# A change to a kernel

A Trainium2 kernel in Tile for eight cores. Each change is traced through the code before it is run; then its result is given, and at the end why.

## The inputs

From the reference program:

~~~python
D_MODEL = 2048
BATCH = 1
SEQ = 256
DEPTH = 1
CONV_WIDTH = D_MODEL // 2
DW_CONV_SIZE = 31
SG_WIDTH = D_MODEL // 2
SG_CHUNK = 128
SG_GROUPS = 8
SG_GROUP_DIM = SG_WIDTH // SG_GROUPS
N_HEADS = D_MODEL // 128
N_KV_GROUPS = 4
HEADS_PER_GROUP = N_HEADS // N_KV_GROUPS
HEAD_DIM = D_MODEL // 32
CMP_BLOCK = 32
CMP_STRIDE = 16
CMP_HIDDEN = 4 * HEAD_DIM
SLC_BLOCK = 64
SLC_TOP_N = 16
WINDOW = 512
NSA_Q_BLOCK = 64
D_FF = 5632
FFN_CONV_SIZE = 3
A_IN = 2 * CONV_WIDTH
B_IN = 2 * SG_WIDTH
Q_IN = N_HEADS * HEAD_DIM
KV_IN = 6 * N_KV_GROUPS * HEAD_DIM
NSA_GATE_IN = 3 * N_HEADS
MERGE_IN = 3 * D_MODEL
N_IN = A_IN + B_IN + Q_IN + KV_IN + NSA_GATE_IN + MERGE_IN
EPS = 1e-6
NEG = -1e30
FORCE = 1e4
kernel_name = "hybrid_conformer_gmlp_nsa_block"
~~~

The reference program's inputs, by name, type and shape, before any split over the cores:

~~~text
x: bfloat16 [1, 256, 2048]
norm_mix_pre: bfloat16 [1, 2048]
norm_mix_post: bfloat16 [1, 2048]
norm_ffn_pre: bfloat16 [1, 2048]
norm_ffn_post: bfloat16 [1, 2048]
w_in: bfloat16 [1, 2048, 12848]
conv_a_w: bfloat16 [1, 31, 1024]
conv_a_b: bfloat16 [1, 1024]
ln_a_g: bfloat16 [1, 1024]
ln_a_b: bfloat16 [1, 1024]
w_a_out: bfloat16 [1, 1024, 2048]
ln_b_g: bfloat16 [1, 1024]
ln_b_b: bfloat16 [1, 1024]
sg_w: bfloat16 [1, 8, 128, 128]
sg_b: bfloat16 [1, 8, 128]
w_b_out: bfloat16 [1, 1024, 2048]
cmp_pe_k: bfloat16 [1, 32, 64]
cmp_w1_k: bfloat16 [1, 32, 64, 256]
cmp_w2_k: bfloat16 [1, 256, 64]
cmp_pe_v: bfloat16 [1, 32, 64]
cmp_w1_v: bfloat16 [1, 32, 64, 256]
cmp_w2_v: bfloat16 [1, 256, 64]
w_c_out: bfloat16 [1, 1024, 2048]
w_o: bfloat16 [1, 2048, 2048]
w_up: bfloat16 [1, 2048, 11264]
ffn_conv_w: bfloat16 [1, 3, 11264]
ffn_conv_b: bfloat16 [1, 11264]
w_down: bfloat16 [1, 5632, 2048]
~~~

## The kernel

This version passes the check below. Parts that the changes do not touch are left out, as marked.

~~~python
import concourse.bass as bass
import concourse.tile as tile
from concourse import mybir
BF = mybir.dt.bfloat16
F32 = mybir.dt.float32
I32 = mybir.dt.int32
ACTF = mybir.ActivationFunctionType
ALU = mybir.AluOpType
AX = mybir.AxisListType
ET = mybir.EngineType
GR = [list(range(8))]
C8 = ("core_a", "core_b", "hbm")
EPS = 1e-6
def input_shard_spec():
    return {
        "w_a_out": (None, None, C8),
        "w_b_out": (None, None, C8),
        "w_c_out": (None, None, C8),
        "w_o": (None, C8, None),
        "w_down": (None, None, C8),
        "sg_w": (None, C8, None, None),
        "sg_b": (None, C8, None),
# ... lines 23 to 34 left out
def kernel(tc, ins, outs):
    nc = tc.nc
    out = outs[0]
    V, S, G, T, SY = nc.vector, nc.scalar, nc.gpsimd, nc.tensor, nc.sync
# ... lines 39 to 43 left out
    with tc.sbuf_pool(name="keep", bufs=1) as P, tc.psum_pool(name="ps", bufs=1) as PS:
        def kt(shape, dt, name):
            return P.tile(shape, dt, name=name)
        def b8(name):
            return P.tile([128, 4096], BF, name=name, tag="b8", bufs=5)
        def psA(shape, dt=F32):
            return PS.tile(shape, dt, name="psA", tag="psA", bufs=4)
        def psB(shape, dt=F32):
            return PS.tile(shape, dt, name="psB", tag="psB", bufs=2)
        def psC(shape, dt=F32):
            return PS.tile(shape, dt, name="psC", tag="psC", bufs=2)
# ... lines 55 to 86 left out
        PRM = kt([128, 35], F32, "PRM")
        fw = [kt([4, 704], BF, f"fw{h}") for h in range(2)]
        FPR = kt([128, 11, 4], F32, "FPR")
        xoT = kt([128, 16, 32], F32, "xoT")
        pbc = kt([128, 256], BF, "pbc")
        gt = kt([128, 3, 2, 256], BF, "gt")
        mg = [kt([128, 2, 128], BF, f"mg{i}") for i in range(2)]
        hist = kt([128, 11, 2], F32, "hist")
        corr = kt([128, 11, 2], F32, "corr")
        def preload(f):
            S.activation(dum[:], epsc[:], f)
        def warm(n):
            p = psC([128, 128])
            for _ in range(n):
                T.matmul(p[:], ones[:], ones[:], start=True, stop=True)
        big = []
        DEPTH = 3
        def ld(o, i, throttle=True):
            d = SY.dma_start(out=o, in_=i)
            if throttle:
                if len(big) >= DEPTH:
                    tc.add_manual_dep(d.ins, big[-DEPTH].ins.name, mybir.DependencyInfo(mybir.DependencyClass.Sync, mybir.DependencyReason.DATA))
                big.append(d)
            return d
        def hold(load, after):
            tc.add_manual_dep(load.ins, after.ins.name, mybir.DependencyInfo(mybir.DependencyClass.Sync, mybir.DependencyReason.DATA))
        EA = tc.sbuf_pool(name="early", bufs=1)
        E = EA.__enter__()
        def et(shape, dt, name):
            return E.tile(shape, dt, name=name)
        MS = tc.manual_schedule()
        with MS, tc.collective(replica_groups=GR, shared_outs=[t[:] for t in shared], sems=30) as cc:
            sem_i = [0]
            def bcast(dst, src, pat, acquire, a2a=False, **kx):
                s = cc.sems[sem_i[0]]
                sem_i[0] += 1
                kw = dict(rearrange=pat) if a2a else dict(repeat=pat)
                inc = cc.remote_dma_broadcast_einops(dst, src, remote_sem=s, **kw, **kx)
                cc.wait_inc(s, inc, acquire=[acquire])
            AGP = "R p f -> S p R f"
# ... lines 127 to 141 left out
            for i in range(2):
                ld(xt[i], x[i * 128:(i + 1) * 128, :], False)
            def colload(t, t0, c0, n, parts=2):
                r = 16 // parts
                for h in range(parts):
                    ld(t[:, h * r:(h + 1) * r, t0:t0 + n], w_in[h * r * 128:(h + 1) * r * 128, bass.ds(c0, n)].rearrange("(k p) c -> p k c", p=128))
                    for _ in range(2):
                        if tiny:
                            ld(*tiny.pop(0), False)
            def w4(name):
                return et([128, 16, 128], BF, name)
# ... lines 153 to 164 left out
            def gload(j):
                t = b8(f"wM{j}")[:].rearrange("p (a b) -> p a b", b=256)
                for h in range(2):
                    d = ld(t[:, 8 * h:8 * h + 8], w_in[1024 * h:1024 * h + 1024, bass.ds(pid * 256 + 6704 + 2048 * j, 256)].rearrange("(k p) c -> p k c", p=128))
                    if j == 0 and h == 0:
                        wM_first.append(d)
                wM[j] = t
# ... lines 172 to 198 left out
            NP = 12
            DV = 14
# ... lines 201 to 209 left out
            S.activation(rst[:, 1, 1:2], ss[:, 2:3], ACTF.Sqrt, scale=1.0 / 2048, bias=epsc[:])
            wb = lambda a, n: PW0[:, a:a + n].unsqueeze(2).broadcast_to([128, n, 128])
            def xnorm(i, h):
                V.tensor_scalar(xn[i][:, 1024 * h:1024 * h + 1024], xt[i][:, 1024 * h:1024 * h + 1024], rst[:, i, 2:3], None, ALU.mult)
            def xtr(i, h):
                pts = []
                for u in range(2):
                    pt = psA([128, 4, 128], BF)
                    for k in range(4):
                        q = 8 * h + 4 * u + k
                        T.transpose(pt[:, k, :], xn[i][:, q * 128:(q + 1) * 128], ident[:])
                    pts.append(pt)
                return pts
            def xev(pt, i, q, eng):
                if eng == "v":
                    V.tensor_tensor(xT[:, q:q + 4, 128 * i:128 * i + 128], pt[:], wb(q, 4), ALU.mult)
                else:
                    for k in range(4):
                        S.activation(xT[:, q + k, 128 * i:128 * i + 128], pt[:, k, :], ACTF.Copy, scale=PW0[:, q + k:q + k + 1])
# ... lines 229 to 271 left out
            def mmT(ps, w, n=16):
                for k in range(n):
                    T.matmul(ps, w(k), xT[:, k, :], start=(k == 0), stop=(k == n - 1))
            def gate_mm(j, i, cs=(0, 1), pg=None, ks=(0, 16)):
                pg = pg or psA([128, 2, 128])
                for c in cs:
                    for k in range(*ks):
                        T.matmul(pg[:, c, :], wM[j][:, k, 128 * c:128 * c + 128], xT[:, k, 128 * i:128 * i + 128], start=(k == 0), stop=(k == 15))
                return j, i, cs, pg
            def gate_ev(j, i, cs, pg):
                c0, c1 = cs[0], cs[-1] + 1
                S.activation(gt[:, j, c0:c1, 128 * i:128 * i + 128], pg[:, c0:c1, :], ACTF.Tanh, scale=0.5)
            def gates(j, i, cs=(0, 1)):
                gate_ev(*gate_mm(j, i, cs))
# ... lines 286 to 290 left out
            S.activation(tg[:], pa[1][:], ACTF.Tanh, scale=0.5)
            mmT(pa[0][:], lambda k: wA[:, k, :])
            hA = et([128, 286], BF, "hA")
            V.memset(hA[:, 0:30], 0.0)
            V.scalar_tensor_tensor(hA[:, 30:286], tg[:], 1.0, pa[0][:], ALU.add, ALU.mult)
            cacc = [et([128, 256], F32, f"cacc{q}") for q in range(2)]
            def vtaps(a, b):
                for k in range(a, b):
                    c = cacc[k % 2]
                    if k < 2:
                        V.tensor_scalar(c[:], hA[:, k:k + 256], hpr[:, k:k + 1], None, ALU.mult)
                    else:
                        V.scalar_tensor_tensor(c[:], hA[:, k:k + 256], hpr[:, k:k + 1], c[:], ALU.mult, ALU.add)
            vtaps(0, 5)
            pc = psA([64, 256])
            mmT(pc[:], lambda k: wC[:, k, :])
            sC = et([64, 8, 4, 15], BF, "sC")
            cv = pc[0:64, :].rearrange("p (n q l) -> p q l n", q=4, l=4)
# ... lines 309 to 311 left out
            for i in range(2):
                for t, fill in ((cmb, -1e30), (cm01, 0.0)):
                    if i == 0:
                        G.memset(t[:], 0.0 if fill else 1.0)
                    G.affine_select(out=t[:, 2 * i:2 * i + 2, :], in_=t[:, 2 * i:2 * i + 2, :], pattern=[[0, 2], [-16, 15]], compare_op=ALU.is_ge, fill=fill, base=128 * i - 31, channel_multiplier=1)
            vtaps(5, 9)
            pp = psC([128, 35], BF)
            T.transpose(pp[:], prow[:], ident[0:35, 0:35])
            V.tensor_copy(PRM[:], pp[:])
            pw = lambda a, n=1: PRM[:, a:a + n]
            hgb = et([128, 2], F32, "hgb")
            V.tensor_scalar(hgb[:], pw(33, 2), 0.5, None, ALU.mult)
            png = psC([128, 2, 48])
            for i in range(2):
                for j in range(2):
                    T.matmul(png[:, i, :], xow[:, j, 128 * i:128 * i + 128], wN[:, j, :], start=(j == 0), stop=(j == 1))
            pkv = psA([128, 256])
            mmT(pkv[:], lambda k: wKV[:, k, :])
            kvs = et([128, 256], BF, "kvs")
            S.copy(kvs[:], pkv[:])
# ... lines 332 to 335 left out
            vtaps(9, DV)
            V.scalar_tensor_tensor(cacc[0][:], cacc[0][:], pw(32), cacc[1][:], ALU.add, ALU.add)
            prw = psC([128, 384])
            T.matmul(prw[:], ones[0:1, :], brow[:], start=True, stop=True)
# ... lines 340 to 395 left out
            for q in range(2):
                d = ld(wo[:, :, 1024 * q:1024 * q + 1024], ins["w_o"][0, :, 1024 * q:1024 * q + 1024].rearrange("(k p) c -> p k c", p=128))
                wo_ld = d if q == 0 else wo_ld
            pu = psA([128, 256])
            mmT(pu[:], lambda k: wU[:, k, :])
            gu = et([128, 256], F32, "gu")
            S.activation(gu[:], pu[:], ACTF.Gelu)
            preload(ACTF.Exp)
            R = et([128, 2, 2, 2], F32, "R")
            V.tensor_reduce(R[:].rearrange("p s b i -> p (s b i)"), stg[:].rearrange("p r f -> p f r"), AX.X, ALU.add)
            V.tensor_scalar(R[:], R[:], 1.0 / 1024, None, ALU.mult)
            vA = et([128, 2, 2], F32, "vA")
            V.scalar_tensor_tensor(vA[:], R[:, 0], -1.0, R[:, 0], ALU.mult, ALU.mult)
            V.scalar_tensor_tensor(vA[:], vA[:], EPS, R[:, 1], ALU.add, ALU.add)
            rm = et([128, 2, 2, 2], F32, "rm")
            nh = et([128, 1], F32, "nh")
            V.memset(nh[:], -0.5)
            G.tensor_tensor(rm[:, 0], vA[:], nh[:].unsqueeze(2).broadcast_to([128, 2, 2]), ALU.pow)
            V.scalar_tensor_tensor(rm[:, 1], R[:, 0], -1.0, rm[:, 0], ALU.mult, ALU.mult)
            S.activation(ngt[:], ngt[:], ACTF.Tanh, scale=0.5)
            V.tensor_scalar(ngt[:], ngt[:], 1.0, 0.5, ALU.add, ALU.mult)
            qs = et([128, 256], BF, "qs")
            qx = et([128, 256], BF, "qx")
            pq = psA([128, 256])
            mmT(pq[:], lambda k: wQ[:, k, :])
            S.mul(qs[:], pq[:], 0.125)
            for h in range(2):
                S.copy(qx[64 * h:64 * h + 64, :], qs[64 - 64 * h:128 - 64 * h, :])
            qd = lambda h, b: (qs if h == b else qx)[64 * b:64 * b + 64, :]
            rs = et([128, 2, 4], F32, "rs")
            nm = et([128, 2, 4], F32, "nm")
            cf = et([128, 2, 4], F32, "cf")
            pr = [et([128, 4, 128 * (i + 1)], BF, f"pr{i}") for i in range(2)]
            pT = [et([128, 4, i + 1, 128], BF, f"pT{i}") for i in range(2)]
            def scores(i, b):
                n = 128 * (i + 1)
                sc = psB([128, 2, n])
                T.matmul(sc[:, :, n - 128:n], ident[:], maskb[:].unsqueeze(1).broadcast_to([128, 2, 128]), start=True, stop=False)
                for h in range(2):
                    for z in range(i + 1):
                        T.matmul(sc[:, h, 128 * z:128 * z + 128], qd(h, b)[:, 128 * i:128 * i + 128], kk[64 * b:64 * b + 64, 128 * z:128 * z + 128], start=False, stop=(h == 1 and z == i))
                V.tensor_reduce(nm[:, i, 2 * b:2 * b + 2], sc[:], AX.X, ALU.max, negate=True)
                for h in range(2):
                    u = 2 * b + h
                    S.activation(pr[i][:, u, :], sc[:, h, :], ACTF.Exp, bias=nm[:, i, u:u + 1], accum_out=rs[:, i, u:u + 1])
            def pscale(i):
                V.reciprocal(cf[:, i, :], rs[:, i, :])
                yield
                V.tensor_tensor(cf[:, i, :].rearrange("p (b h) -> p b h", b=2), cf[:, i, :].rearrange("p (b h) -> p b h", b=2), ngt[:, i, :].rearrange("p (h g) -> p g h", h=2)[:, 1:3, :], ALU.mult)
                yield
                for u in range(4):
                    V.tensor_scalar(pr[i][:, u, :], pr[i][:, u, :], cf[:, i, u:u + 1], None, ALU.mult)
                    yield
            def ptrans(i):
                ptp = psC([128, 4, i + 1, 128], BF)
                for u in range(4):
                    for z in range(i + 1):
                        T.transpose(ptp[:, u, z, :], pr[i][:, u, 128 * z:128 * z + 128], ident[:])
                (V.tensor_copy if i == 0 else S.copy)(pT[i][:], ptp[:])
            pvt = psC([128, 2, 128], BF)
            for z in range(2):
                T.transpose(pvt[:, z, :], vT[:, 128 * z:128 * z + 128], ident[:])
            pb = psA([128, 2, 2, 128])
            for s in range(2):
                for i in range(2):
                    T.matmul(pb[:, s, i, :], rm[:, s, 0, i:i + 1].broadcast_to([128, 128]), identf[:], start=True, stop=True)
            vh = et([128, 2, 128], F32, "vh")
            vb = et([128, 2, 128], BF, "vb")
            for i in range(2):
                G.tensor_scalar(vh[:, i, :], gv[:, i, :], rm[:, 0, 1, i:i + 1], rm[:, 1, 1, i:i + 1], ALU.mult, ALU.add)
            G.tensor_tensor(vh[:], vh[:], gbc.unsqueeze(1).broadcast_to([128, 2, 128]), ALU.mult)
            G.tensor_tensor(vb[:], vh[:], bbc.unsqueeze(1).broadcast_to([128, 2, 128]), ALU.add)
            hz = et([128, 4, 15], F32, "hz")
            V.tensor_reduce(hz[:].rearrange("p a n -> p (a n)"), rcH[:].rearrange("p r f -> p f r"), AX.X, ALU.add)
            th = et([128, 4, 15], F32, "th")
            S.activation(th[:], hz[:], ACTF.Tanh, scale=0.5)
            vt = et([128, 2, 128], BF, "vt")
            V.tensor_copy(vt[:], pvt[:])
            yc = et([128, 256], F32, "yc")
            V.tensor_tensor(yc[:], yy[:, 0, :], pb[:, 0].rearrange("p a b -> p (a b)"), ALU.mult)
            V.tensor_scalar(th[:], th[:], 1.0, 0.5, ALU.add, ALU.mult)
            V.tensor_tensor(yc[:], yc[:], pb[:, 1].rearrange("p a b -> p (a b)"), ALU.add)
            hs = et([128, 4, 15], F32, "hs")
            V.tensor_tensor(hs[:], th[:], hz[:], ALU.mult)
            tA = et([128, 256], F32, "tA")
            S.activation(tA[:], yc[:], ACTF.Tanh, scale=hgb[:, 0:1], bias=hgb[:, 1:2])
            ya = et([128, 256], F32, "ya")
            G.tensor_scalar(ya[:], yc[:], hgb[:, 0:1], hgb[:, 1:2], ALU.mult, ALU.add)
            scores(0, 0)
            hh = et([128, 4, 15], BF, "hh")
            V.tensor_copy(hh[:], hs[:])
            hl = et([128, 2, 15], BF, "hl")
            V.tensor_tensor(hl[:], hs[:, 0:2], hh[:, 0:2], ALU.subtract)
            scores(0, 1)
            ptw = psC([128, 128], BF)
            T.transpose(ptw[:], sgw[:], ident[:])
            sgT = et([128, 128], BF, "sgT")
            V.tensor_tensor(sgT[:], ptw[:], mask01[:], ALU.mult)
            g00 = gate_mm(0, 0, (0,))
            pkc = psC([64, 15])
            for t in range(2):
                for z, h_ in enumerate((hh, hl)):
                    T.matmul(pkc[:], w2[:, 0, t, :], h_[:, t, :], start=(t == 0 and z == 0), stop=(t == 1 and z == 1))
            pvc = psC([15, 64])
            for t in range(2):
                T.matmul(pvc[:], hh[:, 2 + t, :], w2[:, 1, t, :], start=(t == 0), stop=(t == 1))
            kcs = et([64, 1], F32, "kcs")
            V.tensor_reduce(kcs[:], pkc[:], AX.X, ALU.add)
            V.tensor_scalar(kcs[:], kcs[:], 1.0 / 15, None, ALU.mult)
            kc = et([64, 15], BF, "kc")
            V.tensor_scalar(kc[:], pkc[:], kcs[:], None, ALU.subtract)
            vc = et([15, 64], BF, "vc")
            S.copy(vc[:], pvc[:])
            gate_mm(0, 0, (1,), g00[3])
            aact = et([128, 256], BF, "aact")
            V.scalar_tensor_tensor(aact[:], tA[:], 1.0, ya[:], ALU.add, ALU.mult)
            bcast(Ag[:], aact[:], AGP, Ag[:])
            scc = psC([128, 2, 2, 15])
            for i in range(2):
                for h in range(2):
                    T.matmul(scc[:, i, h, :], qd(h, 0)[:, 128 * i:128 * i + 128], kc[:], start=True, stop=True)
            gate_ev(0, 0, (0, 1), g00[3])
            s1 = et([128, 4, 15], F32, "s1")
            m1 = et([128, 4], F32, "m1")
            e1 = et([128, 4, 15], F32, "e1")
            pcm = et([128, 4, 15], BF, "pcm")
            p0, p1 = pscale(0), pscale(1)
            nxt = lambda p: next(p, None)
            nxt(p0)
            V.tensor_tensor(s1[:], scc[:].rearrange("p i h n -> p (i h) n"), cmb[:], ALU.add)
            nxt(p0)
            V.tensor_reduce(m1[:], s1[:], AX.X, ALU.max)
            nxt(p0)
            V.tensor_tensor(s1[:], s1[:], m1[:].unsqueeze(2).broadcast_to([128, 4, 15]), ALU.subtract)
            S.activation(e1[:], s1[:], ACTF.Exp)
            for _ in range(4):
                nxt(p0)
            scores(1, 0)
            V.tensor_tensor(e1[:], e1[:], cm01[:], ALU.mult)
            V.tensor_reduce(m1[:], e1[:], AX.X, ALU.add)
            scores(1, 1)
            V.tensor_scalar(m1[:], m1[:], 1e-30, None, ALU.max)
            pf = psA([128, 2, 128])
            for i in range(2):
                T.matmul(pf[:, i, :], vb[:, i, :], sgT[:], start=True, stop=True)
            fs = et([128, 2, 128], F32, "fs")
            bact = et([128, 256], BF, "bact")
            gates(1, 0, (0,))
            V.reciprocal(m1[:], m1[:])
            V.tensor_tensor(m1[:].rearrange("p (i h) -> p i h", i=2), m1[:].rearrange("p (i h) -> p i h", i=2), ngt[:].rearrange("p i (h g) -> p i g h", h=2)[:, :, 0, :], ALU.mult)
            V.tensor_tensor(pcm[:], e1[:], m1[:].unsqueeze(2).broadcast_to([128, 4, 15]), ALU.mult)
            V.tensor_tensor(fs[:], pf[:], sgb.unsqueeze(1).broadcast_to([128, 2, 128]), ALU.add)
            V.tensor_tensor(bact[:], fs[:].rearrange("p a b -> p (a b)"), gu[:], ALU.mult)
            bcast(Bg[:], bact[:], AGP, Bg[:])
            ptrans(0)
            for _ in range(7):
                nxt(p1)
            gates(1, 0, (1,))
            ptc = psC([15, 4, 128], BF)
            for u in range(4):
                T.transpose(ptc[:, u, :], pcm[:, u, :], ident[:])
            pTc = et([15, 4, 128], BF, "pTc")
            V.tensor_copy(pTc[:], ptc[:])
            gates(0, 1, (0,))
            ptrans(1)
            gates(2, 0)
            po = psA([128, 256])
            for i in range(2):
                for h in range(2):
                    o = po[64 * h:64 * h + 64, 128 * i:128 * i + 128]
                    for b in range(2):
                        for z in range(i + 1):
                            T.matmul(o, vt[:, z, 64 * b:64 * b + 64], pT[i][:, 2 * b + h, z, :], start=(b == 0 and z == 0), stop=False)
                    T.matmul(o, vc[:], pTc[:, 2 * i + h, :], start=False, stop=True)
            oT = et([128, 256], BF, "oT")
            o_done = S.copy(oT[:], po[:])
            hold(wo_ld, o_done)
            bcast(Cg[:], oT[:], AGP, Cg[:])
            EA.__exit__(None, None, None)
            LA = tc.sbuf_pool(name="late", bufs=1, reuse_waits="tile")
            L = LA.__enter__()
            def lt(shape, dt, name, **k):
                return L.tile(shape, dt, name=name, **k)
            small = []
            xob = b8("xo")
            xo = xob[0:32, 0:2048]
            for i in range(2):
                small.append((xo[16 * i:16 * i + 16, :], x[bass.ds(pid * 16 + 128 * i, 16), :]))
            for h in range(2):
                small.append((fw[h][0:3, :], ins["ffn_conv_w"][0, :, bass.ds(pid * 704 + 5632 * h, 704)]))
                small.append((fw[h][3:4, :], ins["ffn_conv_b"][:, bass.ds(pid * 704 + 5632 * h, 704)]))
            small.append((pbc[:], ins["norm_ffn_post"][0].partition_broadcast(128)))
            wu = lt([128, 16, 1408], BF, "wu")
            wul = {}
            for tag, c0, o0, n, parts in (("ga", 0, 0, 448, 4), ("va", 5632, 768, 384, 4), ("gb", 448, 448, 256, 2), ("vb", 5632 + 384, 1152, 256, 2), ("vm", 5632 + 640, 704, 64, 1)):
                r = 16 // parts
                for q in range(parts):
                    wul[tag, q] = ld(wu[:, r * q:r * q + r, o0:o0 + n], w_up[128 * r * q:128 * r * (q + 1), bass.ds(pid * 704 + c0, n)].rearrange("(k p) c -> p k c", p=128))
                    if (tag, q) == ("ga", 1):
                        for _ in range(6):
                            ld(*small.pop(0), False)
                    elif tag == "va" and small:
                        ld(*small.pop(0), False)
            hold(wul["ga", 0], o_done)
            GI = {"a": 0, "b": 1, "c": 2}
            G_ = {"a": Ag, "b": Bg, "c": Cg}
            def branch_mm(i, n):
                p = psA([128, 2, 128])
                for c in range(2):
                    for k in range(8):
                        T.matmul(p[:, c, :], wxo[n][:, k, 128 * c:128 * c + 128], G_[n][:, k, 128 * i:128 * i + 128], start=(k == 0), stop=(k == 7))
                return p
            def branch_ev(i, n, p):
                m = lt([128, 2, 128], F32, f"m{n}", tag=f"m{n}", bufs=2)
                V.scalar_tensor_tensor(m[:], gt[:, GI[n], :, 128 * i:128 * i + 128], 1.0, p[:], ALU.add, ALU.mult)
                return m
            def branch_out(i, n):
                return branch_ev(i, n, branch_mm(i, n))
            sndb = b8("snd")
            snd = [sndb[:, 2048 * i:2048 * i + 2048].rearrange("p (s j t) -> p s j t", s=8, t=16) for i in range(2)]
            def wo_ev(i, jq, p):
                dst = snd[i][:, :, 4 * jq:4 * jq + 4, :].rearrange("p s j t -> p j s t")
                src = p[:].rearrange("p j (s t) -> p j s t", s=8)
                if jq % 2 == 0:
                    return S.mul(dst, src, 0.5)
                else:
                    return V.tensor_scalar(dst, src, 0.5, None, ALU.mult)
            def wo_all(i, before):
                pw1 = [psA([128, 4, 128]) for _ in range(4)]
                for c in range(2):
                    before(c)
                    for jq in range(4):
                        for jj in range(4):
                            j = 4 * jq + jj
                            T.matmul(pw1[jq][:, jj, :], wo[:, c, 128 * j:128 * j + 128], mg[i][:, c, :], start=(c == 0 and jj == 0), stop=(c == 1 and jj == 3))
                for jq in range(4):
                    e = wo_ev(i, jq, pw1[jq])
                return e
            def wo_first():
                for jq in range(4):
                    p = psA([128, 4, 128])
                    for jj in range(4):
                        j = 4 * jq + jj
                        for k in range(2):
                            T.matmul(p[:, jj, :], wo[:, k, 128 * j:128 * j + 128], mg[0][:, k, :], start=(k == 0), stop=(k == 1))
                    e = wo_ev(0, jq, p)
                return e
            def wo_send(i):
                bcast(rcv[i][:], snd[i].rearrange("p s j t -> p s (j t)"), A2P, rcv[i][:], a2a=True)
            bc16 = lambda a: a.unsqueeze(2).broadcast_to([128, 16, 16])
            bcj = lambda a: a.unsqueeze(1).broadcast_to([128, 16, 16])
            st = [dict() for _ in range(2)]
            def sum_mm(i):
                st[i]["mx"] = mx = psB([128, 16, 16])
                for r in range(8):
                    T.matmul(mx[:].rearrange("p a b -> p (a b)"), ident[:], rcv[i][:, r, :], start=(r == 0), stop=(r == 7))
            def sum_ev(i):
                d = st[i]
                d["xw"] = xw = lt([128, 16, 16], F32, f"xw{i}")
                V.tensor_tensor(xw[:], d["mx"][:], bc16(pw(0, 16)), ALU.mult)
                d["sq"] = sq = lt([128, 16, 16], BF, f"sq{i}")
                S.activation(sq[:], d["mx"][:], ACTF.Square)
            def norm_sum(i):
                sum_mm(i)
                sum_ev(i)
            def stat_mm(i, n):
                p = psC([128, 16])
                for j in range(16):
                    T.matmul(p[:], ones[:], st[i][n][:, j, :], start=(j == 0), stop=(j == 15))
                st[i]["p" + n] = p
            def rstd(i, n, name):
                r = lt([128, 16], F32, name)
                q = lt([128, 16], F32, name + "q")
                S.activation(r[:], st[i]["p" + n][:], ACTF.Sqrt, scale=1.0 / 2048, bias=epsc[:])
                V.reciprocal(q[:], r[:])
                return q
            def norm_post(i):
                d = st[i]
                r1 = rstd(i, "sq", f"r1{i}")
                d["x1"] = x1 = lt([128, 16, 16], F32, f"x1{i}")
                V.tensor_tensor(x1[:], d["xw"][:], bcj(r1[:]), ALU.mult)
                V.tensor_tensor(x1[:], x1[:], xoT[:, :, 16 * i:16 * i + 16], ALU.add)
                d["sq2"] = sq2 = lt([128, 16, 16], BF, f"sq2{i}")
                S.activation(sq2[:], x1[:], ACTF.Square)
                d["hw"] = hw = lt([128, 16, 16], F32, f"hw{i}")
                (V if i == 0 else G).tensor_tensor(hw[:], x1[:], bc16(pw(16, 16)), ALU.mult)
            def norm_pre(i):
                d = st[i]
                r2 = rstd(i, "sq2", f"r2{i}")
                h2 = lt([128, 16, 16], BF, f"h2{i}")
                e = V.tensor_tensor(h2[:], d["hw"][:], bcj(r2[:]), ALU.mult)
                if i == 0:
                    hold(wul["va", 3], e)
                bcast(Hg[i][:].rearrange("p r j t -> p r (j t)"), h2[:].rearrange("p j t -> p (j t)"), AGP, Hg[i][:])
            def send_x1(i):
                d = st[i]
                x1b = lt([128, 8, 32], BF, f"x1b{i}")
                S.copy(x1b[:], d["x1"][:].rearrange("p (s j) t -> p s (j t)", s=8))
                bcast(X1g[i][:].rearrange("p r j t -> p r (j t)"), x1b[:], A2P, X1g[i][:], a2a=True)
            m = {}
            def half_ba(i):
                m[i] = branch_out(i, "a")
                b = branch_out(i, "b")
                V.tensor_tensor(m[i][:], m[i][:], b[:], ALU.add)
            def half_c(i):
                c = branch_out(i, "c")
                V.tensor_tensor(mg[i][:], c[:], m[i][:], ALU.add)
            half_ba(0)
            gates(0, 1, (1,))
            half_c(0)
            gates(1, 1, (0,))
            hold(wul["ga", 2], wo_first())
            wo_send(0)
            gates(1, 1, (1,))
            gates(2, 1)
            preload(ACTF.Sqrt)
            norm_sum(0)
            pxo = psC([128, 16, 32], BF)
            for k in range(16):
                T.transpose(pxo[:, k, :], xo[:, 128 * k:128 * k + 128], ident[0:32, 0:32])
            V.tensor_copy(xoT[:], pxo[:])
            pfw = psA([128, 11, 4], BF)
            for h in range(2):
                for j in range(5):
                    T.transpose(pfw[:, 5 * h + j, :], fw[h][:, 128 * j:128 * j + 128], ident[0:4, 0:4])
                T.transpose(pfw[64 * h:64 * h + 64, 10, :], fw[h][:, 640:704], ident[0:4, 0:4])
            stat_mm(0, "sq")
            V.tensor_copy(FPR[:], pfw[:])
            a1 = branch_mm(1, "a")
            norm_post(0)
            b1 = branch_mm(1, "b")
            stat_mm(0, "sq2")
            c1 = [psA([128, 128]) for _ in range(2)]
            for c in range(2):
                for k in range(8):
                    T.matmul(c1[c][:], wxo["c"][:, k, 128 * c:128 * c + 128], Cg[:, k, 128:256], start=(k == 0), stop=(k == 7))
            m[1] = branch_ev(1, "a", a1)
            b = branch_ev(1, "b", b1)
            V.tensor_tensor(m[1][:], m[1][:], b[:], ALU.add)
            norm_pre(0)
            mc = lt([128, 2, 128], F32, "mc", tag="mc", bufs=2)
            def merge_c(c):
                V.scalar_tensor_tensor(mc[:, c, :], gt[:, 2, c, 128:256], 1.0, c1[c][:], ALU.add, ALU.mult)
                V.tensor_tensor(mg[1][:, c, :], mc[:, c, :], m[1][:, c, :], ALU.add)
            hold(wul["gb", 1], wo_all(1, merge_c))
            wo_send(1)
            send_x1(0)
            wd = [b8(f"wd{q}")[:].rearrange("p (r j c) -> p r j c", r=8, c=256) for q in range(2)]
            wde = b8("wde")
            wd2 = wde[:, 0:2048].rearrange("p (r c) -> p r c", c=256)
            wdm = wde[:, 2048:3072].rearrange("p (q c) -> p q c", c=256)
            wdn = ins["w_down"][0]
            for q in range(2):
                for r in range(8):
                    ld(wd[q][:, r], wdn[704 * r + 256 * q:704 * r + 256 * q + 256, :].rearrange("(j p) c -> p j c", p=128), r % 4 == 0)
            wv = wdn.rearrange("(r q) c -> q r c", q=704)
            ld(wd2, wv[512:640])
            for r in range(8):
                ld(wdm[16 * r:16 * r + 16], wdn[704 * r + 640:704 * r + 704, :].rearrange("(q p) c -> p q c", p=16), False)
            fsl = lambda h, j, a: FPR[:, 5 * h + j, a:a + 1]
            def up_mm(i, j, gap=None):
                p = [psA([128, 128]) for _ in range(2)]
                for h in range(2):
                    if h and gap:
                        gap()
                    for k in range(16):
                        w = wu[:, k, 768 * h + 128 * j:768 * h + 128 * j + 128]
                        T.matmul(p[h][:], w, Hg[i][:, :, k, :], start=(k == 0), stop=(k == 15))
                return p
            def mix_mm(i):
                p = psA([128, 128])
                for k in range(16):
                    T.matmul(p[:], wu[:, k, 640:768], Hg[i][:, :, k, :], start=(k == 0), stop=(k == 15))
                return p
            side = [iter(())]
            def tick():
                next(side[0], None)
            def tap0(y, p, f, hd):
                S.activation(y, p, ACTF.Identity, bias=f(3), scale=f(2))
                if hd is not None:
                    S.copy(hd, p[:, 126:128])
            def tap12(y, p, f, c):
                V.scalar_tensor_tensor(y[:, 1:128], p[:, 0:127], f(1), y[:, 1:128], ALU.mult, ALU.add)
                tick()
                V.scalar_tensor_tensor(y[:, 2:128], p[:, 0:126], f(0), y[:, 2:128], ALU.mult, ALU.add)
                tick()
                if c is not None:
                    G.tensor_tensor(y[:, 0:2], y[:, 0:2], c, ALU.add)
            def up_conv(i, j, p, mid=None):
                y = [lt([128, 128], F32, f"y{h}", tag=f"y{h}", bufs=5) for h in range(2)]
                for h in range(2):
                    tap0(y[h][:], p[h][:], lambda a: fsl(h, j, a), hist[:, 5 * h + j, :] if i == 0 else None)
                for h in range(2):
                    tap12(y[h][:], p[h][:], lambda a: fsl(h, j, a), corr[:, 5 * h + j, :] if i == 1 else None)
                    if h == 0 and mid:
                        mid()
                return y, lt([128, 128], F32, "t", tag="t", bufs=5)
            def up_act(y, t, o):
                S.activation(t[:], y[0][:], ACTF.Silu)
                V.tensor_tensor(o, t[:], y[1][:], ALU.mult)
                tick()
            def mix_conv(i, p):
                y = lt([128, 128], F32, "ym", tag="ym", bufs=2)
                f = lambda a: FPR[:, 10, a:a + 1]
                tap0(y[:], p[:], f, hist[:, 10, :] if i == 0 else None)
                tap12(y[:], p[:], f, corr[:, 10, :] if i == 1 else None)
                t = lt([128, 128], F32, "tm", tag="tm", bufs=2)
                return y, t
            def mix_act(i, y, t):
                S.activation(t[64:128, :], y[0:64, :], ACTF.Silu)
                am = lt([128, 128], BF, "am", tag="am", bufs=2)
                V.tensor_tensor(am[64:128, :], t[64:128, :], y[64:128, :], ALU.mult)
                bcast(acm[i][:], am[64:128, :], "R (q p) f -> S (R p) q f", acm[i][:], sizes={"p": 16})
            ats = {}
            def finish(i, j, y, t):
                if j == "m":
                    mix_act(i, y, t)
                    return
                if j == 4:
                    at = lt([128, 128], BF, "at4", tag="at4", bufs=2)
                    up_act(y, t, at[:])
                    bcast(ac2[i][:], at[:], AGP, ac2[i][:])
                    return
                if j % 2 == 0:
                    ats[i, j // 2] = lt([128, 2, 128], BF, "at", tag="at", bufs=3)
                at = ats[i, j // 2]
                up_act(y, t, at[:, j % 2, :])
                if j % 2 == 1:
                    bcast(act[i][j // 2][:], at[:].rearrange("p j t -> p (j t)"), AGP, act[i][j // 2][:])
            x1t = []
            x1ps = [lt([128, 2, 8, 16], BF, f"x1p{i}") for i in range(2)]
            def x1_tokens(i):
                x1p = x1ps[i]
                px = psC([128, 256], BF)
                for j in range(2):
                    T.transpose(px[:, 128 * j:128 * j + 128], x1p[:, j].rearrange("p r t -> p (r t)"), ident[:])
                t = lt([128, 256], F32, f"x1t{i}")
                S.copy(t[:], px[:])
                x1t.append(t)
            order = [0, 1, 2, 3, "m", 4]
            pend = []
            def up_tile(i, j, mid=None, flush=1, gap=None, half=None):
                p = mix_mm(i) if j == "m" else up_mm(i, j, gap)
                if mid:
                    mid()
                y, t = mix_conv(i, p) if j == "m" else up_conv(i, j, p, half)
                while len(pend) >= flush:
                    finish(*pend.pop(0))
                pend.append((i, j, y, t))
            def second_norm():
                norm_pre(1)
                send_x1(1)
            up_tile(0, 0, None, 9)
            up_tile(0, 1, lambda: stat_mm(1, "sq"), 9, lambda: norm_sum(1), lambda: norm_post(1))
            up_tile(0, 2, lambda: stat_mm(1, "sq2"), 1, None, second_norm)
            up_tile(0, 3)
            for j in ("m", 4):
                up_tile(0, j)
            finish(*pend.pop())
            f0, f1 = FPR[:, :, 0], FPR[:, :, 1]
            ctmp = lt([128, 11], F32, "ctmp")
            V.tensor_tensor(corr[:, :, 1], f0, hist[:, :, 1], ALU.mult)
            V.tensor_tensor(ctmp[:], f1, hist[:, :, 1], ALU.mult)
            V.tensor_tensor(corr[:, :, 0], f0, hist[:, :, 0], ALU.mult)
            V.tensor_tensor(corr[:, :, 0], corr[:, :, 0], ctmp[:], ALU.add)
            for i in range(2):
                G.tensor_copy(x1ps[i][:], X1g[i][:].rearrange("p r j t -> p j r t"))
            def down(i):
                p = psB([128, 256])
                first = [True]
                def mm(l, r, last=False):
                    T.matmul(p[:], l, r, start=first[0], stop=last)
                    first[0] = False
                for q in range(2):
                    a = act[i][q][:].rearrange("p r (j t) -> p r j t", j=2)
                    for r in range(8):
                        for j in range(2):
                            mm(a[:, r, j, :], wd[q][:, r, j, :])
                for q in range(4):
                    mm(acm[i][:, q, :], wdm[:, q, :])
                for r in range(8):
                    mm(ac2[i][:, r, :], wd2[:, r, :], r == 7)
                stD = lt([128, 1], F32, f"stD{i}")
                jk = lt([128, 256], F32, f"jk{i}")
                e = S.activation(jk[:], p[:], ACTF.Square, accum_out=stD[:])
                if i == 1:
                    hold(store(0, 0, 128), e)
                bcast(stDg[i][:], stD[:], AGP, stDg[i][:])
                z = lt([128, 256], F32, f"z{i}")
                V.tensor_tensor(z[:], p[:], pbc[:], ALU.mult)
                return z
            def store(i, a, n, eng=SY):
                return eng.dma_start(out=out[0, 128 * i + a:128 * i + a + n, :].rearrange("t (r c) -> t r c", r=8), in_=Fg[i][a:a + n])
            def down_rstd():
                b = lt([128, 1], I32, "rDb")
                q = lt([128, 4], F32, "rDq")
                v, t = q[:, 0:1], q[:, 1:2]
                V.tensor_reduce(v, stDg[0][:].rearrange("p r s -> p s r"), AX.X, ALU.add)
                yield
                V.tensor_scalar(v, v, 1.0 / 2048, EPS, ALU.mult, ALU.add)
                yield
                V.tensor_scalar(b[:], v.bitcast(I32), -0.5, 1597463007.0, ALU.mult, ALU.add)
                yield
                y = b[:].bitcast(F32)
                for it in range(2):
                    V.tensor_tensor(t, y, y, ALU.mult)
                    yield
                    V.scalar_tensor_tensor(t, t, -0.5, v, ALU.mult, ALU.mult)
                    yield
                    V.scalar_tensor_tensor(q[:, 2 + it:3 + it], t, 1.5, y, ALU.add, ALU.mult)
                    yield
                    y = q[:, 2 + it:3 + it]
                rD0.append(y)
            rD0 = []
            def down_out(i, z):
                if i == 0:
                    r = rD0[0]
                else:
                    rD = lt([128, 3], F32, f"rD{i}")
                    V.tensor_reduce(rD[:, 0:1], stDg[i][:].rearrange("p r s -> p s r"), AX.X, ALU.add)
                    S.activation(rD[:, 1:2], rD[:, 0:1], ACTF.Sqrt, scale=1.0 / 2048, bias=epsc[:])
                    V.reciprocal(rD[:, 2:3], rD[:, 1:2])
                    r = rD[:, 2:3]
                fb = lt([128, 256], BF, f"fb{i}")
                V.scalar_tensor_tensor(fb[:], z[:], r, x1t[i][:], ALU.mult, ALU.add)
                pieces = [(0, 128, None)] if i == 0 else [(0, 32, SY), (32, 32, S), (64, 32, SY), (96, 32, S)]
                for a, n, eng in pieces:
                    bcast(Fg[i][a:a + n], fb[a:a + n], AGP, Fg[i][a:a + n])
                    if eng:
                        store(i, a, n, eng)
            up_tile(1, 0)
            up_tile(1, 1, lambda: x1_tokens(0))
            up_tile(1, 2, lambda: x1_tokens(1))
            up_tile(1, 3)
            finish(*pend.pop())
            z0 = down(0)
            up_tile(1, "m")
            side[0] = down_rstd()
            up_tile(1, 4)
            finish(*pend.pop())
            for _ in side[0]:
                pass
            preload(ACTF.Sqrt)
            down_out(0, z0)
            down_out(1, down(1))
            LA.__exit__(None, None, None)
~~~

## The check

Each version is built for the chip and then run in the instruction-level simulator with its race detector on. The run must end, and the outputs must be finite and agree with the reference within bounds. A version can fail by a data race, a semaphore race, a deadlock, NaN or inf, wrong values, a read of memory that it has not written, or a refusal by the build. The simulator fills memory that was never written with NaN and refuses most reads of bytes that still belong to an earlier tile. Tile gives a tile its slot at its first write; tiles of one tag take their slots in the order in which the code first writes them, while other ready work may be reordered; a deadlock over slots is found when the kernel is built.

## Change 1, to the kernel above

~~~diff
--- before.py
+++ after.py
@@ -585,12 +585,14 @@
                 small.append((fw[h][0:3, :], ins["ffn_conv_w"][0, :, bass.ds(pid * 704 + 5632 * h, 704)]))
                 small.append((fw[h][3:4, :], ins["ffn_conv_b"][:, bass.ds(pid * 704 + 5632 * h, 704)]))
             small.append((pbc[:], ins["norm_ffn_post"][0].partition_broadcast(128)))
-            wu = lt([128, 16, 1408], BF, "wu")
+            wu = lt([128, 16, 1472], BF, "wu")
             wul = {}
-            for tag, c0, o0, n, parts in (("ga", 0, 0, 448, 4), ("va", 5632, 768, 384, 4), ("gb", 448, 448, 256, 2), ("vb", 5632 + 384, 1152, 256, 2), ("vm", 5632 + 640, 704, 64, 1)):
+            for tag, c0, o0, n, parts in (("ga", 0, 0, 448, 4), ("va", 5632, 768, 384, 4), ("gb", 448, 448, 256, 2), ("vb", 5632 + 384, 1152, 320, 2)):
                 r = 16 // parts
                 for q in range(parts):
                     wul[tag, q] = ld(wu[:, r * q:r * q + r, o0:o0 + n], w_up[128 * r * q:128 * r * (q + 1), bass.ds(pid * 704 + c0, n)].rearrange("(k p) c -> p k c", p=128))
+                    if tag == "vb":
+                        G.tensor_copy(wu[:, r * q:r * q + r, 704:768], wu[:, r * q:r * q + r, 1408:1472])
                     if (tag, q) == ("ga", 1):
                         for _ in range(6):
                             ld(*small.pop(0), False)
@@ -678,11 +680,12 @@
                 d["sq2"] = sq2 = lt([128, 16, 16], BF, f"sq2{i}")
                 S.activation(sq2[:], x1[:], ACTF.Square)
                 d["hw"] = hw = lt([128, 16, 16], F32, f"hw{i}")
-                (V if i == 0 else G).tensor_tensor(hw[:], x1[:], bc16(pw(16, 16)), ALU.mult)
-            def norm_pre(i):
+                G.tensor_tensor(hw[:], x1[:], bc16(pw(16, 16)), ALU.mult)
+            def norm_pre(i, mid=lambda: None):
                 d = st[i]
                 r2 = rstd(i, "sq2", f"r2{i}")
                 h2 = lt([128, 16, 16], BF, f"h2{i}")
+                mid()
                 e = V.tensor_tensor(h2[:], d["hw"][:], bcj(r2[:]), ALU.mult)
                 if i == 0:
                     hold(wul["va", 3], e)
@@ -732,11 +735,14 @@
             m[1] = branch_ev(1, "a", a1)
             b = branch_ev(1, "b", b1)
             V.tensor_tensor(m[1][:], m[1][:], b[:], ALU.add)
-            norm_pre(0)
             mc = lt([128, 2, 128], F32, "mc", tag="mc", bufs=2)
+            def gate_c(c):
+                V.scalar_tensor_tensor(mc[:, c, :], gt[:, 2, c, 128:256], 1.0, c1[c][:], ALU.add, ALU.mult)
             def merge_c(c):
-                V.scalar_tensor_tensor(mc[:, c, :], gt[:, 2, c, 128:256], 1.0, c1[c][:], ALU.add, ALU.mult)
+                if c:
+                    gate_c(c)
                 V.tensor_tensor(mg[1][:, c, :], mc[:, c, :], m[1][:, c, :], ALU.add)
+            norm_pre(0, lambda: gate_c(0))
             hold(wul["gb", 1], wo_all(1, merge_c))
             wo_send(1)
             send_x1(0)
~~~

### Trace

1. The diff, hunk by hunk.
 - (a) `wu` grows from [128, 16, 1408] to [128, 16, 1472] in pool "late".
 - (b) The load table loses "vm" and "vb" grows from 256 to 320 columns. "vb" still has 2 parts.
 - (c) After each "vb" load, a new `G.tensor_copy` moves columns 1408:1472 of `wu` to 704:768, for 8 values of k.
 - (d) In `norm_post`, `hw` of i = 0 moves from V to G.
 - (e) `norm_pre` gets a `mid` hook between `rstd` and the `h2` multiply.
 - (f) The first line of `merge_c` becomes `gate_c`. `gate_c(0)` runs as `mid` of `norm_pre(0)`, which now stands after the `mc` allocation. `gate_c(1)` stays in `merge_c(1)`.

2. Hunk (a), space. The growth is 64 × 16 × 2 = 2048 bytes per partition. The left-out lines hold part of the "keep" pool, so no total can be formed. The growth is small next to 208 KiB, so this is a minor risk only.

3. Hunk (b), columns. With `c0 = 5632 + 384` and n = 320, the load brings value columns 384 to 703 of the core's 704. They land at 1152..1471.
 - Value columns 384..639 land at 1152..1407. `up_mm` with h = 1, j = 4 reads 768 + 512 = 1280..1407, which are value columns 512..639. This agrees.
 - Value columns 640..703 land at 1408..1471. The old "vm" load put `5632 + 640` onward at 704..767, and the copy now puts the same columns there.
 - `mix_mm` reads 640:768, so it sees gate 640..703 and value 640..703 as before. For k, q = 0 gives 0:8 and q = 1 gives 8:16, so all 16 are covered.

 The values are right once the copy has run.

4. Hunk (b), the load list. "vb" has r = 16 // 2 = 8 and two trips, as before. `small` has 2 + 4 + 1 = 7 entries. Six leave at ("ga", 1) and the seventh at the first "va" trip. Removing "vm" takes one entry out of `big`, so the first `wd` load that is throttled depends on a load one place earlier. No key `wul["vm", ...]` is read anywhere printed. This closes.

5. Hunk (c), legality. Source and destination are bf16 in SBUF, both [128, 8, 64], starting at partition 0. The Trainium skill lists `tensor_copy` among GpSimd's memory operations and bars it only from PSUM. The ranges 704:768 and 1408:1472 do not overlap. The copy reads bytes that the "vb" DMA has just written in the same tile, so Tile makes the copy wait for that DMA. The operand is legal, and the wait is real.

6. Hunk (c), where the copy sits. The whole body runs inside `MS = tc.manual_schedule()`, and the code interleaves work by hand (`nxt(p0)`, `warm`, `preload`), so each engine's queue follows code order. The skill states that GpSimdE's queue is strict FIFO. The question is what the copy at q = 0 waits for, and what stands behind it on G.
 - The load is issued on SY through `ld`. The order there is ga0, ga1, the small ones, ga2, ga3, va0, va1, va2, va3, gb0, gb1, vb0, vb1.
 - Holds are added later in the code: ga0 on `o_done`, ga2 on `wo_first()`, va3 on the `e` of `norm_pre(0)`, and gb1 on the last `wo_ev` of `wo_all(1, merge_c)`.
 - The skill says that a DMA's semaphore wait happens on the issuing sequencer before dispatch. SY therefore stops at va3 until `e` is done, and vb0 behind it cannot be issued.

 So the q = 0 copy cannot start before `h2` of half 0 has been computed.

7. Hunk (d), what `e` needs. `e = V.tensor_tensor(h2[:], d["hw"][:], bcj(r2[:]), ALU.mult)` reads `hw` of i = 0. Its writer was `(V if i == 0 else G).tensor_tensor(hw[:], ...)`, which ran on V for i = 0. It is now `G.tensor_tensor(hw[:], x1[:], ...)`, which comes from `norm_post(0)`. That call stands far below the load loop in the code. On G the order is therefore copy q = 0, copy q = 1, `hw` of i = 0.

8. The chain, link by link.
 - G's head is copy q = 0, which waits for the vb0 DMA.
 - vb0 on SY stands behind va3, which waits by `hold(wul["va", 3], e)` for `e`.
 - `e` on V waits for `hw` of i = 0.
 - `hw` of i = 0 on G stands behind copy q = 0.

 This is a closed cycle of four waits. It does not depend on timing, since each link is a queue order or a declared dependency. gb1 repeats it: it waits for a `wo_ev` that needs `mg[1]`. `merge_c(0)` and `merge_c(1)` write that on V behind `e`.

9. Could the cycle be broken?
 - The data-driven part of va3's wait is explicit, a Sync-class dependency through `hold`, so it is kept.
 - Throttling adds waits on earlier loads only, and none of these frees vb0 early.
 - The one opening is that Tile might lift `hw` in front of the copies as ready work. The manual schedule speaks against that, and no printed line puts `hw` before the copies.
 - In the earlier version no G instruction waited for a load behind va3 before `e`, and `hw` of i = 0 was on V. That version had no such cycle. Either half of the change alone would leave `hw` free of this chain.

10. Hunk (f), the rest. `gate_c(0)` reads `c1[0]`, written by T before `norm_pre(0)` in the code, and `gt[:, 2, 0, 128:256]`, written by `gates(2, 1)` earlier. It writes `mc[:, 0, :]`, and `mc` is allocated above its first call. `merge_c(0)` then skips the gate and reads `mc[:, 0, :]`, so nothing is computed twice.

 Slots of "psA": a1, b1, c1[0] and c1[1] fill all four. a1 and b1 are freed by the two `branch_ev` calls, c1[0] by `gate_c(0)`, and c1[1] by `gate_c(1)`. `pw1[3]` takes c1[1]'s slot and needs `gate_c(1)`, which depends on no `pw1` matmul. V reaches it after `merge_c(0)`, so the slots alone make no cycle. PSUM is read by V only here, and `mid` adds no GpSimd access to PSUM.

11. Hunk (d), operands. `hw`, `x1` and `PRM` are SBUF tiles in F32, and the same instruction already ran on G for i = 1. It is legal. Its only fault is its place in the queue.

12. Weighing. Column arithmetic, operands and PSUM slots close. The cycle of step 8 is met before any second-half work: G stops at the first `wu` copy, SY at va3, and the other engines stop behind them. It holds on every schedule that keeps G's code order. Space for 2 KiB is a lesser doubt. The forecast is a deadlock, found at the build or when the simulator stops. The residual chance of a pass lies in the builder reordering G.

Verdict before the run: it deadlocks (chance of passing: 9 in 100).

### Result

The version deadlocked.

~~~text
concourse.bass_interp.DeadlockException: Deadlock detected!
Core 0, ins I-1036, InstDMACopy from kernel.py::105 deadlocked waiting for instruction I-1388, InstTensorTensor from kernel.py::689 to complete in instruction I-1036
Core 0, ins I-1037, InstDMACopy from kernel.py::105 deadlocked waiting for instruction I-1036, InstDMACopy from kernel.py::105 to start in instruction I-1037
Core 0, ins I-1038, InstDMACopy from kernel.py::105 deadlocked waiting for instruction I-1433, InstTensorScalarPtr from kernel.py::624 to complete in instruction I-1038
Core 0, ins I-1038, InstDMACopy from kernel.py::105 deadlocked waiting for instruction I-1037, InstDMACopy from kernel.py::105 to start in instruction I-1038
Core 0, ins I-1040, InstTensorCopy from kernel.py::595 deadlocked waiting for instruction I-1039, InstDMACopy from kernel.py::105 to complete in instruction I-1040
Core 0, ins I-1042, InstTensorCopy from kernel.py::595 deadlocked waiting for instruction I-1041,
~~~

## Trying a fix

Step 8 found this cycle: I-1036 is va3, waiting for I-1388, `h2` at line 689; I-1040 at line 595 waits for I-1039, vb0. The printed message is cut. The copies must follow `hw` on G, yet precede `mix_mm`; just before the "m" tile, needed sends also precede them.

~~~diff
--- before.py
+++ after.py
@@ -592,6 +592,4 @@
                 for q in range(parts):
                     wul[tag, q] = ld(wu[:, r * q:r * q + r, o0:o0 + n], w_up[128 * r * q:128 * r * (q + 1), bass.ds(pid * 704 + c0, n)].rearrange("(k p) c -> p k c", p=128))
-                    if tag == "vb":
-                        G.tensor_copy(wu[:, r * q:r * q + r, 704:768], wu[:, r * q:r * q + r, 1408:1472])
                     if (tag, q) == ("ga", 1):
                         for _ in range(6):
@@ -856,4 +854,6 @@
             up_tile(0, 2, lambda: stat_mm(1, "sq2"), 1, None, second_norm)
             up_tile(0, 3)
+            for q in range(2):
+                G.tensor_copy(wu[:, 8 * q:8 * q + 8, 704:768], wu[:, 8 * q:8 * q + 8, 1408:1472])
             for j in ("m", 4):
                 up_tile(0, j)
~~~

G now reaches `hw` of both halves before either copy, so `h2` releases va3, and the last `wo_ev` releases gb1 and then vb0 and vb1. Both copies precede the first `mix_mm` in the code and cover all 16 k. No tile or count is added, and the build already placed the wider `wu`. The remaining risk is a second fault hidden by the deadlock, in the reordered `gate_c` work or in left-out lines; it looks small. Chance of passing: 88 in 100.

The patched version passed the check.

The run confirms that the deadlock is gone and the outputs agree; the patched version was not run on a chip. The patch cures the fault and keeps every part of the change, giving up only an earlier place for the copies. A place after `send_x1(0)` also closes no printed cycle, but is untested.

## Why change 1 failed

The rule that decides is that under `tc.manual_schedule()` each engine's queue follows code order, so an instruction that waits holds up what stands behind it on its engine, together with the code's `hold` calls. Before the change the load loop put no compute on G, so no G instruction ahead of `e` waited for a load behind va3.

On a chip. The build stops while the instructions are being ordered, so no program exists and nothing reaches a chip.

The trace in hindsight. The forecast was right, and step 8 decided it. The message confirms the holds and the copy's wait; the `hw` link lies beyond the printed part.

Step 6 is false in a detail: "ga0, ga1, the small ones, ga2". Six small loads go there; the seventh, `pbc`, follows va0. The cycle is unaffected.

Step 8's "closed cycle of four waits" is miscounted. Its second bullet holds two, vb0 behind va3 and va3 on `e`, so the cycle has five. It is closed all the same.

Step 12's "before any second-half work" is also false: the code puts `gates(0, 1, (1,))`, both `gates(1, 1, ...)` calls and `gates(2, 1)` ahead of `norm_sum(0)`, and those matmuls and activations wait for nothing in the cycle. The deadlock is unaffected.

Step 9's "Either half of the change alone would leave `hw` free of this chain" proves less than it suggests: the copy alone would also block any send on Pool that `h2` needs through `rcv[0]`. That is not run. The patch moves the copies behind `hw` and behind those sends alike, so its run does not tell which of the two closed the cycle first; it shows that the copies' place was the fault.

Code order under `manual_schedule` was inferred. The result settles step 9's doubt about reordering. The space doubt of step 2 closes too, since the patched version keeps 1472 columns.

To carry over. When an instruction that waits for a load is put on an in-order engine queue, follow every hold on that load and on the loads queued before it, and check that none needs work standing later on the same engine.
